# A change to a kernel

A Trainium2 kernel in raw Bass. Each change is traced through the code before it is run; then its result is given, and at the end why.

## The inputs

From the reference program:

~~~python
D_MODEL = 1024
BATCH = 1
SEQ = 512
DEPTH = 2
N_MIXERS = 2
N_LAYERS_A = (DEPTH + 1) // 2
N_LAYERS_B = DEPTH // 2
EPS = 1e-6
N_MOD = 6
MLA_HEADS = 16
Q_LORA = 512
KV_LORA = 256
QK_NOPE = 64
QK_ROPE = 32
V_HEAD = 64
ROPE_THETA = 10000.0
Q_BLOCK = 128
MASK_VALUE = -1e30
GDN_HEADS = 8
GDN_DK = 128
GDN_DV = 128
CONV_K = 4
CHUNK = 64
D_FF = 2816
N_EXPERTS = 8
TOP_K = 2
D_FF_EXPERT = 1408
MLA_IN = Q_LORA + KV_LORA + QK_ROPE
GDN_QKV = 2 * GDN_HEADS * GDN_DK + GDN_HEADS * GDN_DV
GDN_IN = GDN_QKV + GDN_HEADS * GDN_DV + 2 * GDN_HEADS
DEPTH_2 = 1
HEAD_DIM = 64
N_BRANCHES = 4
BRANCH_WIDTH = 256
RWKV_HEADS = 4
RWKV_WIDTH = RWKV_HEADS * HEAD_DIM
RWKV_DECAY_RANK = 64
RWKV_ICL_RANK = 64
RWKV_GATE_RANK = 128
RWKV_DECAY_SCALE = 0.606531
RWKV_LN_EPS = 64e-5
RWKV_COLS = 3 * RWKV_WIDTH + RWKV_DECAY_RANK + RWKV_ICL_RANK + RWKV_GATE_RANK
DIL_PATTERNS = ((128, 1), (512, 4), (2048, 16))
DIL_GROUPS = 3
DIL_HEADS_PER_GROUP = 4
DIL_QKV = DIL_HEADS * HEAD_DIM
def setup_inputs(seed=0):
    out = dict(first_inputs(seed))
    for name, value in second_inputs(seed + 1).items():
        if name != "x":
            out[name + "_2"] = value
    return out
def setup_inputs(seed=0):
    import zlib
    import numpy as np
    out = dict(_drawn_inputs(seed))
    spreads = {}
    factors = {'mla_q_norm': 6.69}
    for name, (base, spread) in spreads.items():
        noise = np.random.default_rng([zlib.crc32(name.encode()), seed]).standard_normal(out[name].shape)
        drawn = base * np.exp(spread * noise) if base else spread * noise
        out[name] = __import__('jax').numpy.asarray(drawn.astype(out[name].dtype))
    for name, factor in factors.items():
        out[name] = (out[name] * factor).astype(out[name].dtype)
    return out
~~~

## The kernel

This version passes the check below. Parts that the changes do not touch are left out, as marked.

~~~python
import math
from contextlib import ExitStack
import numpy as np
import concourse.bass as bass
from concourse import mybir
F32 = mybir.dt.float32
F32R = mybir.dt.float32r
I32 = mybir.dt.int32
ALU = mybir.AluOpType
ACT = mybir.ActivationFunctionType
AX = mybir.AxisListType.X
S = 512
P = 128
NEG = -1e30
FE = 1408
TILES = [-(-min(512, 1024 // (r + 1)) // 128) for r in range(8)]
BASE = [128 * sum(TILES[:r]) for r in range(8)]
ROWS = 128 * sum(TILES)
FEW = [3, 2, 1, 1, 1, 1, 1, 1]
DIL = [(128, 1), (512, 4), (2048, 16)]
def pieces(K, M):
    out, off = [], 0
    KB, MB = K // P, M // P
    for m0 in range(0, MB, 2):
        mw = min(2, MB - m0)
        step = -(-KB // -(-KB // 8))
        for k0 in range(0, KB, step):
            kc = min(step, KB - k0)
            out.append((off, k0, kc, m0, mw))
            off += P * kc * mw * P
    return out
def pack(w):
    K, M = w.shape
    out = []
    for _, k0, kc, m0, mw in pieces(K, M):
        blk = w[k0 * P:(k0 + kc) * P, m0 * P:(m0 + mw) * P]
        out.append(blk.reshape(kc, P, mw * P).transpose(1, 0, 2).reshape(-1))
    return np.concatenate(out)
def fm(v):
    return np.asarray(v).reshape(-1, P).T
def bc(v):
    v = np.asarray(v).reshape(1, -1)
    return np.broadcast_to(v, (P, v.shape[1]))
def interleave(a, b):
    K = a.shape[0]
    return np.stack([a.reshape(K, -1, P), b.reshape(K, -1, P)], axis=2).reshape(K, -1)
def slopes(n):
    return 2.0 ** (-8.0 * np.arange(1, n + 1) / n)
def tables():
    p = np.arange(P)[:, None]
    rel = p - (np.arange(512)[None, :] - 384)
    out = [np.where(rel >= 0, 0.0, NEG)]
    sl = slopes(12).reshape(3, 4)
    for g, (win, d) in enumerate(DIL):
        ok = (rel >= 0) & (rel % d == 0) & (rel <= win)
        for h in range(4):
            out.append(np.where(ok, -sl[g, h] * rel * 64.0 ** 0.5, NEG))
    for h in range(4):
        out.append(np.where(rel >= 0, -slopes(4)[h] * rel * 32.0 ** 0.5, NEG))
    return np.ascontiguousarray(np.stack(out).astype(np.float32))
def constants():
    i, j = np.arange(P)[None, :], np.arange(P)[:, None]
    c = {}
    c["ident"] = np.eye(P)
    c["ones"] = np.ones((P, P))
    c["tri"] = (j <= i) * 1.0
    same = (i // 64) == (j // 64)
    c["tri64"] = ((j <= i) & same) * 1.0
    c["blk64"] = same * 1.0
    for s in (1, 2, 4, 8, 16, 32, 64):
        c[f"lev{s}"] = -1.0 * ((i // (2 * s) == j // (2 * s)) & ((i // s) % 2 == 1) & ((j // s) % 2 == 0))
    c["mneg"] = np.where(j <= i, 0.0, NEG)
    c["up_s"] = ((j < i) & same) * 1.0
    c["up_i"] = ((j <= i) & same) * 1.0
    c["up_n"] = ((j <= i) & same) * -1.0
    c["hsel"] = np.stack([np.arange(P) < 64, np.arange(P) >= 64], axis=1) * 1.0
    half = 16
    inv = (np.float32(10000.0) ** (-np.arange(half, dtype=np.float32) / np.float32(half)))
    c["inv"] = np.tile(inv, 8).reshape(P, 1)
    c["sgn"] = np.where((np.arange(P) // 16) % 2 == 0, -1.0, 1.0).reshape(P, 1)
    c["e6"] = np.full((P, 1), 1e-6)
    c["e5"] = np.full((P, 1), 1e-5)
    c["e64"] = np.full((P, 1), 64e-5)
    c["tiny"] = np.full((P, 1), 1e-24)
    c["lnq"] = np.full((P, 1), -0.5 * math.log(128.0))
    c["rank"] = np.broadcast_to(8.0 - np.arange(8), (P, 8))
    c["io8"] = np.broadcast_to(np.arange(8), (P, 8))
    c["lim"] = np.broadcast_to(128 * np.array(FEW), (P, 8))
    c["base"] = np.broadcast_to(np.array(BASE), (P, 8))
    return {k: np.asarray(v, np.float32) for k, v in c.items()}
PRM = [("ab0", 48), ("ab1", 48), ("c", 8), ("nm0", 8), ("nm1", 8), ("nf0", 8), ("nf1", 8), ("qn", 4), ("kvn", 2),
       ("cw", 96), ("alog", 8), ("dtb", 8), ("on", 1), ("fin", 8), ("wr", 64),
       ("mpre", 8), ("mpost", 8), ("fpre", 8), ("fpost", 8), ("gb", 32), ("mu", 8), ("w0", 2), ("a0", 2),
       ("kk", 2), ("ka", 2), ("rk", 2), ("wup", 256), ("gup", 256), ("lng", 256), ("lnb", 256),
       ("lam", 128), ("sub", 64), ("dw", 62), ("dwb", 2), ("clg", 2), ("clb", 2)]
def params(a):
    f = lambda n: np.asarray(a[n])
    v = {}
    v["ab0"], v["ab1"] = fm(f("ada_b")[0]), fm(f("ada_b")[1])
    v["c"] = fm(f("c"))
    v["nm0"], v["nm1"] = fm(f("norm_mix")[0]), fm(f("norm_mix")[1])
    v["nf0"], v["nf1"] = fm(f("norm_ffn")[0]), fm(f("norm_ffn")[1])
    v["qn"], v["kvn"] = fm(f("mla_q_norm")), fm(f("mla_kv_norm"))
    v["cw"] = f("gdn_conv_w")[0].reshape(4, 24, P).transpose(2, 1, 0).reshape(P, 96)
    v["alog"], v["dtb"] = bc(f("gdn_a_log")), bc(f("gdn_dt_bias"))
    v["on"] = fm(f("gdn_out_norm"))
    v["fin"] = fm(f("final_norm"))
    v["wr"] = f("moe_w_router")[0].reshape(8, P, 8).transpose(1, 0, 2).reshape(P, 64)
    for n, k in (("mpre", "norm_mix_pre_2"), ("mpost", "norm_mix_post_2"), ("fpre", "norm_ffn_pre_2"),
                 ("fpost", "norm_ffn_post_2"), ("gb", "gate_bias_2"), ("mu", "rwkv_mu_2"), ("w0", "rwkv_w0_2"),
                 ("a0", "rwkv_a0_2"), ("kk", "rwkv_k_k_2"), ("ka", "rwkv_k_a_2"), ("rk", "rwkv_r_k_2"),
                 ("dwb", "conv_dw_b_2"), ("clg", "conv_ln_g_2"), ("clb", "conv_ln_b_2")):
        v[n] = fm(f(k))
    v["wup"] = np.concatenate([f("rwkv_w_up_2")[0], f("rwkv_a_up_2")[0]], axis=0)
    v["gup"] = f("rwkv_g_up_2")[0]
    v["lng"], v["lnb"] = bc(f("rwkv_ln_g_2")), bc(f("rwkv_ln_b_2"))
    v["lam"] = bc(np.concatenate([f("diff_lam_q1_2")[0], f("diff_lam_k1_2")[0], f("diff_lam_q2_2")[0], f("diff_lam_k2_2")[0]]))
    v["sub"] = bc(f("diff_subln_g_2"))
    v["dw"] = f("conv_dw_w_2")[0].reshape(31, 2, P).transpose(2, 1, 0).reshape(P, 62)
    return np.concatenate([v[n].reshape(P, w) for n, w in PRM], axis=1)
def weights(a):
    f = lambda n: np.asarray(a[n])
    w = {}
    wi = f("mla_w_in")[0]
    kr = wi[:, 768:800]
    krs = np.concatenate([kr[:, 16:], kr[:, :16]], axis=1)
    w["win"] = np.concatenate([wi[:, :768], kr, krs, kr, krs], axis=1)
    qb = f("mla_w_qb")[0].reshape(512, 16, 96)
    rope = qb[:, :, 64:]
    swap = np.concatenate([rope[:, :, 16:], rope[:, :, :16]], axis=2)
    w["wq"] = np.concatenate([part[:, g:g + 2].reshape(512, -1) for g in range(0, 16, 2) for part in (qb[:, :, :64], rope, swap)], axis=1)
    kvb = f("mla_w_kvb")[0].reshape(256, 16, 128)
    for g in range(8):
        w[f"wk{g}"] = kvb[:, 2 * g:2 * g + 2, :64].reshape(256, 128)
    w["wv"] = kvb[:, :, 64:].reshape(256, 1024)
    w["wo"] = f("mla_w_out")[0]
    gu, dn = f("ffn_w_gate_up")[0], f("ffn_w_down")[0]
    for e in range(2):
        sl = slice(e * FE, (e + 1) * FE)
        w[f"gu0_{e}"] = interleave(gu[:, :2816][:, sl], gu[:, 2816:][:, sl])
        w[f"dn0_{e}"] = dn[sl]
    w["gin"] = f("gdn_w_in")[0][:, :4096]
    w["go"] = f("gdn_w_out")[0]
    w["gba"] = np.concatenate([f("gdn_w_in")[0][:, 4096:], np.zeros((1024, 112), np.float32)], axis=1)
    w2 = f("w_in_2")[0]
    w["rw"] = w2[:, 0:1024]
    w["dqk"] = w2[:, 1024:1024 + 1536]
    w["dv"] = w2[:, 2560:3328]
    w["fqk"] = w2[:, 3328:3840]
    w["fv"] = w2[:, 3840:4096]
    w["cv"] = interleave(w2[:, 4096:4352], w2[:, 4352:4608])
    gate = w2[:, 4608:].reshape(1024, 4, 8, P)
    w["gt"] = gate.transpose(0, 2, 1, 3).reshape(1024, 4096)
    wb = f("w_branch_2")[0].reshape(4, 256, 8, P)
    w["wb"] = wb.transpose(1, 2, 0, 3).reshape(256, 4096)
    w["wo2"] = f("w_out_2")[0]
    g2, u2, d2 = f("ffn_w_gate_2")[0], f("ffn_w_up_2")[0], f("ffn_w_down_2")[0]
    for e in range(2):
        sl = slice(e * FE, (e + 1) * FE)
        w[f"gu2_{e}"] = interleave(g2[:, sl], u2[:, sl])
        w[f"dn2_{e}"] = d2[sl]
    ada = f("ada_w")
    for i in range(2):
        w[f"ada{i}"] = ada[i]
    w = {k: pack(v) for k, v in w.items()}
    gu = f("moe_w_gate_up")[0]
    w["gu1"] = np.concatenate([pack(interleave(gu[e, :, :FE], gu[e, :, FE:])) for e in range(8)])
    w["dn1"] = np.concatenate([pack(f("moe_w_down")[0][e]) for e in range(8)])
    return w
WSHAPE = {"win": (1024, 896), "wq": (512, 2048), "wv": (256, 1024), "wo": (1024, 1024),
          "gin": (1024, 4096), "go": (1024, 1024), "gba": (1024, 128), "rw": (1024, 1024), "dqk": (1024, 1536), "dv": (1024, 768),
          "fqk": (1024, 512), "fv": (1024, 256), "cv": (1024, 512), "gt": (1024, 4096), "wb": (256, 4096),
          "wo2": (1024, 1024), "ada0": (1024, 6144), "ada1": (1024, 6144)}
for _g in range(8):
    WSHAPE[f"wk{_g}"] = (256, 128)
for _l, _n in ((0, 2), (1, 8), (2, 2)):
    for _e in range(_n):
        WSHAPE[f"gu{_l}_{_e}"] = (1024, 2 * FE)
        WSHAPE[f"dn{_l}_{_e}"] = (FE, 1024)
class Core:
    def __init__(self, nc):
        self.nc = nc
        self.eng = {"p": nc.tensor, "a": nc.scalar, "v": nc.vector, "g": nc.gpsimd, "s": nc.sync}
        self.sem = {n: nc.alloc_semaphore("s_" + n) for n in "pavg"}
        self.n = {n: 0 for n in "pavg"}
        self.seen = {n: {} for n in "pavgs"}
        self.dsem = [nc.alloc_semaphore(f"s_d{i}") for i in range(120)]
        self.dn = [0] * 120
        self.side = 0
        self.di = {"hw": 0, "sw": 0}
        for i, s in enumerate(self.dsem):
            self.sem[f"d{i}"] = s
        self.deferred = []
    def wait(self, e, toks):
        for t in toks:
            if t is None:
                continue
            if isinstance(t, list):
                self.wait(e, t)
                continue
            s, v = t
            if self.seen[e].get(s, 0) < v:
                self.eng[e].wait_ge(self.sem[s], v)
                self.seen[e][s] = v
    def op(self, e, fn, toks):
        self.wait(e, toks)
        fn(self.eng[e]).then_inc(self.sem[e], 1)
        self.n[e] += 1
        return (e, self.n[e])
    def v(self, fn, *toks):
        return self.op("v", fn, toks)
    def a(self, fn, *toks):
        return self.op("a", fn, toks)
    def g(self, fn, *toks):
        return self.op("g", fn, toks)
    def mm(self, out, lhsT, rhs, start, stop, *toks, inc=False):
        self.wait("p", toks)
        m = self.nc.tensor.matmul(out, lhsT, rhs, start=start, stop=stop, skip_group_check=True)
        if inc:
            m.then_inc(self.sem["p"], 1)
            self.n["p"] += 1
            return ("p", self.n["p"])
        return None
    def tr(self, out, in_, ident, *toks, inc=False):
        self.wait("p", toks)
        m = self.nc.tensor.transpose(out, in_, ident)
        if inc:
            m.then_inc(self.sem["p"], 1)
            self.n["p"] += 1
            return ("p", self.n["p"])
        return None
    def counter(self, e):
        kind = "sw" if e == "g" else "hw"
        i = self.di[kind] % 20 + (20 if e == "g" else 0) + 40 * self.side
        self.di[kind] += 1
        if self.dn[i]:
            self.wait(e, [(f"d{i}", self.dn[i])])
        return i
    def dma(self, e, out, in_, *toks):
        self.wait(e, toks)
        i = self.counter(e)
        self.eng[e].dma_start(out, in_).then_inc(self.dsem[i], 16)
        self.dn[i] += 16
        return (f"d{i}", self.dn[i])
    def dma_rows(self, out, in_, rows, scatter, *toks):
        self.wait("g", toks)
        i = self.counter("g")
        at = bass.IndirectOffsetOnAxis(rows, 0)
        d = self.nc.gpsimd.indirect_dma_start(out, at, in_, None) if scatter else self.nc.gpsimd.indirect_dma_start(out, None, in_, at)
        d.then_inc(self.dsem[i], 16)
        self.dn[i] += 16
        return (f"d{i}", self.dn[i])
    def last(self):
        return [(n, self.n[n]) for n in "pavg" if self.n[n]]
    def barrier(self):
        toks = self.last()
        for e in "pavg":
            self.wait(e, toks)
        return toks
    def branch(self, flag, yes, no, keep, rings):
        assert not self.deferred
        start = (dict(self.n), {e: dict(m) for e, m in self.seen.items()}, keep.state(),
                 [[(s, list(s.free)) for s in r.slots] for r in rings])
        reg = self.nc.values_load(flag, min_val=0, max_val=1)
        ends = []
        for side, (guard, body) in enumerate(((lambda: self.nc.If(reg), yes), (self.nc.Else, no)), 1):
            n, seen, weights, slots = start
            self.n, self.seen = dict(n), {e: dict(m) for e, m in seen.items()}
            keep.restore(weights)
            for r, ss in zip(rings, slots):
                r.slots = [s for s, _ in ss]
                for s, f in ss:
                    s.done(*f)
            self.side = side
            with guard():
                body()
                self.barrier()
                if side == 2:
                    for e in "pavg":
                        left = ends[0][0][e] - self.n[e]
                        assert left >= 0
                        while left:
                            step = min(left, 128)
                            self.eng[e].sem_inc(self.sem[e], step)
                            left -= step
            ends.append((dict(self.n), self.seen, keep.state()))
        self.side = 0
        self.n = ends[0][0]
        self.seen = {e: {s: min(v, ends[1][1][e][s]) for s, v in m.items() if s in ends[1][1][e]} for e, m in ends[0][1].items()}
        toks = self.last()
        keep.join(ends[0][2], ends[1][2], toks)
        for r in rings:
            for s in r.slots:
                s.done(*toks)
        return toks
    def flush(self):
        todo, self.deferred = self.deferred, []
        for f in todo:
            f()
class Slot:
    def __init__(self, ap):
        self.ap = ap
        self.free = []
        self.busy = False
    def done(self, *toks):
        self.free = list(toks)
        self.busy = False
class Ring:
    def __init__(self, aps):
        self.slots = [Slot(a) for a in aps]
    def take(self):
        for i, s in enumerate(self.slots):
            if not s.busy:
                self.slots.append(self.slots.pop(i))
                s.busy = True
                return s
        raise AssertionError("ring is full")
    @staticmethod
    def quarter(slots):
        r = Ring([s.ap[:, c:c + P] for s in slots for c in range(0, 512, P)])
        for i, s in enumerate(r.slots):
            s.free = slots[i // 4].free
        return r
NST = 3
class Weights:
    def __init__(self, k, dram, st, wh, wl, items):
        self.k, self.dram = k, dram
        self.known = items is not None
        self.items = list(items) if self.known else []
        self.st, self.wh, self.wl = st, wh, wl
        self.sem = [k.nc.alloc_semaphore(f"s_w{i}") for i in range(NST)]
        for i, s in enumerate(self.sem):
            k.sem[f"w{i}"] = s
        self.parts = {n: pieces(*s) for n, s in WSHAPE.items()}
        self.sfree = [[] for _ in range(NST)]
        self.hfree = [[] for _ in range(2)]
        self.pos = 0
        self.loaded = 0
        self.nsplit = 0
        self.split = {}
        self.dtok = {}
        self.order = {}
        self.given = set(range(-NST, 0))
        self.expert = None
        self.load()
    def state(self):
        return (self.pos, self.loaded, self.nsplit, dict(self.order), set(self.given), dict(self.split), list(self.sfree), list(self.hfree),
                dict(self.dtok), len(self.items))
    def restore(self, s):
        self.pos, self.loaded, self.nsplit = s[0:3]
        self.order, self.given, self.split = dict(s[3]), set(s[4]), dict(s[5])
        self.sfree, self.hfree, self.dtok = list(s[6]), list(s[7]), dict(s[8])
        if not self.known:
            del self.items[s[9]:]
    def join(self, a, b, toks):
        assert a[0:5] == b[0:5] and a[8:] == b[8:] and a[5].keys() == b[5].keys()
        self.split = {i: (hi, lo, [toks] * len(wt)) for i, (hi, lo, wt) in self.split.items()}
        self.sfree = [toks for _ in self.sfree]
        self.hfree = [toks for _ in self.hfree]
    def size(self, i):
        name, n, _ = self.items[i]
        _, _, kc, _, mw = self.parts[name][n]
        return kc, mw
    def load(self):
        while self.loaded < len(self.items) and self.loaded - NST in self.given:
            if self.expert is None and self.items[self.loaded][0][:3] in ("gu1", "dn1"):
                break
            self.loaded += 1
            self.start(self.loaded - 1)
    def start(self, i):
        name, n, _ = self.items[i]
        off, _, kc, _, mw = self.parts[name][n]
        w = kc * mw * P
        self.k.wait("s", self.sfree[i % NST])
        if name[:3] in ("gu1", "dn1"):
            src = self.dram[name[:3]].rearrange("(e f) -> e f", e=8)[bass.DynSlice(self.expert[int(name[4:])], 1), off:off + P * w]
            src = src.rearrange("e (p n) -> (e p) n", p=P)
        else:
            src = self.dram[name][off:off + P * w].rearrange("(p n) -> p n", p=P)
        self.k.nc.sync.dma_start(self.st[:, i % NST, 0:w], src).then_inc(self.sem[i % NST], 16)
        self.dtok[i] = (f"w{i % NST}", 16 * (i // NST + 1))
    def experts(self, ids, tok):
        self.k.wait("s", [tok])
        self.expert = [self.k.nc.values_load(ids[0:1, r:r + 1], engines=[mybir.EngineType.SP], min_val=0, max_val=7) for r in range(8)]
        self.load()
    def prepare(self, i):
        if i >= len(self.items) or i in self.split or self.items[i][2] or i >= self.loaded:
            return
        kc, mw = self.size(i)
        w, b = kc * mw * P, self.nsplit % 2
        self.nsplit += 1
        self.order[i] = b
        wt = []
        for k0, k1 in ((0, (kc + 1) // 2), ((kc + 1) // 2, kc)):
            c = slice(k0 * mw * P, k1 * mw * P)
            src, hi, lo = self.st[:, i % NST, c], self.wh[:, b, c], self.wl[:, b, c]
            th = self.k.a(lambda e: e.activation(hi, src, ACT.Copy), self.dtok[i], self.hfree[b])
            tl = self.k.v(lambda e: e.tensor_tensor(lo, src, hi.bitcast(F32), ALU.subtract), th, self.hfree[b])
            wt += [[th, tl]] * (k1 - k0)
        self.split[i] = (self.wh[:, b, 0:w], self.wl[:, b, 0:w], wt)
        self.sfree[i % NST] = wt[-1]
        self.given.add(i)
        self.load()
    def take(self, name, n, raw=False):
        i = self.taken = self.pos
        self.pos += 1
        if not self.known:
            self.items.append((name, n, raw))
            self.load()
        assert self.items[i] == (name, n, raw), (self.items[i], name, n)
        kc, mw = self.size(i)
        v = lambda ap: ap.rearrange("p (k m) -> p k m", k=kc)
        if raw:
            nxt = next((j for j in range(i + 1, min(i + NST, len(self.items))) if not self.items[j][2]), None)
            if nxt is not None:
                self.prepare(nxt)
            return v(self.st[:, i % NST, 0:kc * mw * P]), None, [self.dtok[i]]
        self.prepare(i)
        nxt = next((j for j in range(i + 1, min(i + NST, len(self.items))) if not self.items[j][2]), None)
        if nxt is not None:
            self.prepare(nxt)
        hi, lo, tk = self.split[i]
        return v(hi), v(lo), tk
    def done(self, tok, i=None):
        i = self.taken if i is None else i
        if self.items[i][2]:
            self.sfree[i % NST] = [tok]
            self.given.add(i)
            self.load()
        else:
            self.hfree[self.order[i]] = [tok]
class Build:
    def __init__(self, nc, d, items=None, stop=99):
        self.nc, self.d, self.items, self.stop = nc, d, items, stop
        self.k = Core(nc)
        self.names = 0
        self.pinned = None
    def sb(self, shape, dt=F32, stack=None, side="left"):
        self.names += 1
        t = self.nc.sbuf_tensor(f"t{self.names}", shape, dt, side=side)
        return (stack or self.top).enter_context(t)
    def run(self):
        with ExitStack() as top:
            self.top = top
            self.setup()
            self.body()
    def setup(self):
        k, nc, d = self.k, self.nc, self.d
        self.banks = Ring([self.top.enter_context(nc.psum_tensor(f"ps{i}", [P, 512], F32)) for i in range(8)])
        n = sum(w for _, w in PRM)
        prm = self.sb([P, n])
        cst = constants()
        cw = sum(v.shape[1] for v in cst.values())
        ct = self.sb([P, cw])
        st = self.sb([P, NST, 2048])
        wh = self.sb([P, 2, 2048], F32R)
        wl = self.sb([P, 2, 2048], F32R)
        self.x = self.sb([P, 8, 512])
        self.mod = [self.sb([P, 48]) for _ in range(2)]
        self.col = self.sb([P, 64])
        self.sq = self.sb([P, 512])
        self.sqn, self.sqt, self.sqfree, self.sqlate = 0, None, [], None
        self.part = Ring([self.sb([P, 256])[:, :] for _ in range(2)])
        self.modbank = None
        self.prm, o = {}, 0
        for name, w in PRM:
            self.prm[name] = prm[:, o:o + w]
            o += w
        o = 0
        self.cst = {}
        for name, v in cst.items():
            self.cst[name] = ct[:, o:o + v.shape[1]]
            o += v.shape[1]
        self.post = k.dma("a", self.sq[:, :].bitcast(I32), d["pos"])
        t1 = k.dma("a", ct[:, :], d["cst"])
        t0 = k.dma("a", prm[:, :], d["prm"])
        t2 = k.dma("a", self.x[:, :, :], d["x"].rearrange("(p k n) -> p k n", p=P, k=8))
        self.prmt = [t0, t1]
        for e in "pavg":
            k.wait(e, [t1])
        self.xtok = [[t2]] * 8
        self.w = Weights(k, d, st, wh, wl, self.items)
    def c(self, n):
        return self.cst[n]
    def gemm(self, name, ids, X, xt, evac):
        for _ in self.gemm_steps(name, ids, X, xt, evac):
            pass
    def gemm_steps(self, name, ids, X, xt, evac):
# ... lines 489 to 491 left out
        KB = WSHAPE[name][0] // P
# ... lines 493 to 536 left out
    def ada(self, i, n):
        for _ in self.ada_steps(i, n):
            pass
    def ada_end(self, i, c, b, p):
        sl = slice(8 * c, 8 * c + 8)
        dst = self.mod[i][:, sl]
        u = self.k.v(lambda e: e.tensor_tensor(dst, b.ap[:, 0:8], self.prm[f"ab{i}"][:, sl], ALU.add), p)
        b.done(u)
        self.mt[i][c] = u
# ... lines 546 to 562 left out
        def sums():
            for m in range(2):
                p = k.mm(b.ap[:, 2 * o + m:2 * o + m + 1], r.ap[:, m * P:(m + 1) * P], self.c("ones")[:, 0:1], True, True, t, b.free,
                         inc=m == 1)
            r.done(p)
            if o == 3:
                self.ada_end(i, c, b, p)
        k.deferred.append(sums)
        yield
    def ada_many(self, todo):
        for i, n in todo:
            yield from self.ada_steps(i, n)
    def stats(self):
        return {"acc": None, "tok": None}
    def square(self, st, src, tok, ring):
        k = self.k
        r = ring.take()
        t = k.a(lambda e: e.activation(r.ap, src, ACT.Square), tok, r.free)
        if st["acc"] is None:
            st["acc"], st["tok"] = r, t
        else:
            acc = st["acc"].ap
            st["tok"] = k.v(lambda e: e.tensor_tensor(acc, acc, r.ap, ALU.add), t, st["tok"])
            r.done(st["tok"])
    def total(self, st, lhsT=None):
        b = self.banks.take()
        p = self.k.mm(b.ap[:, :], lhsT if lhsT is not None else self.c("ones"), st["acc"].ap, True, True, st["tok"], b.free, inc=True)
        st["acc"].done(p)
        return b, p
    def square_pe(self, bank, m, ring):
        k = self.k
        r = ring.take()
        t = k.a(lambda e: e.activation(r.ap, self.x[:, m, :], ACT.Square), self.xtok[m], r.free)
        p = k.mm(bank.ap[:, :], self.c("ones"), r.ap, m == 0, m == 7, t, bank.free if m == 0 else [], inc=True)
        r.done(p)
        return bank, p
# ... lines 599 to 612 left out
    def xsum(self):
        if self.sqlate:
            (r, t), self.sqlate = self.sqlate, None
            self.sqt = self.k.v(lambda e: e.tensor_tensor(self.sq[:, :], self.sq[:, :], r.ap, ALU.add), t, self.sqt)
            r.done(self.sqt)
    def x_stats(self):
        slot = Slot(self.sq[:, :])
        p = self.total({"acc": slot, "tok": self.sqt})
        self.sqfree = slot.free
        return p
    def rstd(self, st, D, eps, dst, *toks, bias=None):
        k = self.k
        b, p = st if isinstance(st, tuple) else self.total(st)
        t = k.a(lambda e: e.activation(dst, b.ap[:, :], ACT.Ln, bias=self.c(eps), scale=1.0 / D), p, *toks)
        b.done(t)
        if bias is None:
            return k.a(lambda e: e.activation(dst, dst, ACT.Exp, scale=-0.5), t)
        return k.a(lambda e: e.activation(dst, dst, ACT.Exp, scale=-0.5, bias=bias), t)
    def split(self, dst, n, src, tok, *free):
        k = self.k
        h, l = dst[0][:, n, :], dst[1][:, n, :]
        th = k.a(lambda e: e.activation(h, src, ACT.Copy), tok, *free)
        tl = k.v(lambda e: e.tensor_tensor(l, src, h.bitcast(F32), ALU.subtract), tok, th, *free)
        return [th, tl]
# ... lines 637 to 639 left out
        def low(m, r, part, th):
            h, l = dst[0][:, m, :], dst[1][:, m, :]
            if part is None:
                tl = k.v(lambda e: e.tensor_tensor(l, r.ap, h.bitcast(F32), ALU.subtract), th, free)
            else:
                tl = k.v(lambda e: e.scalar_tensor_tensor(l, r.ap, part, h.bitcast(F32), ALU.add, ALU.subtract), th, free)
            r.done(tl)
            out.append([th, tl])
# ... lines 648 to 670 left out
    def mod_gain(self, i, which, norm, toks):
        k = self.k
        sc = self.mod[i][:, 8 * which + 8:8 * which + 16]
        o = (i * 2 + (which > 0)) * 8
        dst = self.col[:, o:o + 8]
        return dst, k.v(lambda e: e.scalar_tensor_tensor(dst, sc, 1.0, self.prm[norm], ALU.add, ALU.mult), toks)
    def pin(self, name):
        if self.pinned != name:
            self.nc.scalar.preload_act_table_set(name)
        self.pinned = name
    def attend(self, units, bufs, scale, fill=None, N=None):
        k = self.k
        st = {}
        N = N or len(units)
        def scores(n):
            segs, _, waits = units[n]
            W = sum(sg[1].shape[1] for sg in segs)
# ... lines 688 to 782 left out
            def evac2(m0, bank, toks):
                for m, b, t in zip(range(m0, m0 + 2), bank, toks):
                    if e_ == n - 1:
                        t = k.v(lambda e: e.tensor_tensor(acc[:, m, :], acc[:, m, :], b.ap[:, :], ALU.add), t, acct[m])
                        last(m, t)
                    elif e_ == 0:
                        t = k.v(lambda e: e.tensor_copy(acc[:, m, :], b.ap[:, :]), t)
                    else:
                        t = k.v(lambda e: e.tensor_tensor(acc[:, m, :], acc[:, m, :], b.ap[:, :], ALU.add), t, acct[m])
                    b.done(t)
                    acct[m] = t
# ... lines 794 to 797 left out
    def lower(self, A, n, ring, levels, tok, ident_b, out, after=None):
        k = self.k
        w = n * P
        T, TT = ring.take(), ring.take()
# ... lines 802 to 812 left out
        for s in levels[1:]:
            B = ring.take()
# ... lines 815 to 842 left out
    def together(self, parts, n, apart, fill=None):
        live, todo, rounds = [], list(parts), 0
        while live or todo:
            if todo and len(live) < n and rounds % apart == 0:
                live.append(todo.pop(0))
            live = [g for g in live if next(g, self) is not self]
            rounds += 1
            if fill:
                fill(rounds)
    def body(self):
        k = self.k
        d = self.d
        self.cond = self.sb([P, 8])
        self.mt = [[None] * 6, [None] * 6]
        self.zeroed = []
        for n, part in enumerate([self.mla, self.ffn0, self.gdn, self.moe, self.branches, self.ffn2]):
            if self.stop > n:
                part()
        toks = [k.dma("s", d["out"].rearrange("(p k n) -> p k n", p=P, k=8)[:, m, :], self.x[:, m, :], self.xtok[m])
                for m in range(8)]
        k.wait("s", toks + self.zeroed)
    def residual(self, i, which, ring, scale=1.0):
        g = self.mod[i][:, 8 * which:8 * which + 8]
        k = self.k
        def add(m, src, tok):
            t = k.v(lambda e: e.scalar_tensor_tensor(self.x[:, m, :], src, g[:, m:m + 1], self.x[:, m, :], ALU.mult, ALU.add),
                    tok, self.xtok[m], self.mt[i][which])
            self.xtok[m] = [t]
            self.xsq(m, ring, scale(m) if callable(scale) else scale)
            return t
        return add
    def mla(self):
        k = self.k
        with ExitStack() as ph:
            X = (self.sb([P, 8, 512], F32R, ph, "right"), self.sb([P, 8, 512], F32R, ph, "right"))
            V = self.sb([P, 4, 1024], stack=ph)
            O = self.sb([P, 4, 1024], stack=ph)
# ... lines 880 to 917 left out
            cos, sin = cs[:, 0, :], cs[:, 1, :]
            for e in "pavg":
                k.wait(e, self.prmt)
            self.condt = k.a(lambda e: e.activation(self.cond[:, :], self.prm["c"], ACT.Silu))
# ... lines 922 to 959 left out
            XK = (X[0][:, 4:6, :], X[1][:, 4:6, :])
# ... lines 961 to 964 left out
            def evac_v(c0, t, b, tok):
                dst = V[:, t, c0:c0 + 256]
                tk = k.a(lambda e: e.activation(dst, b.ap[:, 0:256], ACT.Copy), tok)
                b.done(tk)
                vt[(c0 // 256, t)] = tk
# ... lines 970 to 993 left out
                def evac_k(m0, bank, toks):
                    b, t = bank[0], toks[0]
                    for h in range(2):
                        t1 = k.a(lambda e: e.activation(k2[h].ap[0:64, :], b.ap[64 * h:64 * h + 64, :], ACT.Copy), t, k2[h].free)
                        tk[h].append(t1)
                    b.done(t1)
                    for h in range(2):
                        tk[h].append(turned)
# ... lines 1002 to 1010 left out
                        def emit(b, z, rl, t, hh=hh, i=i):
                            dst = O[:, i, hh * 64:hh * 64 + 64]
                            t = k.v(lambda e: e.tensor_scalar(dst, b.ap[:, 0:64], rl, None, ALU.mult), z, t, free_o)
                            ot[(hh, i)] = t
                            return t
# ... lines 1016 to 1055 left out
            def evac_o(m0, bank, toks):
                for m, b, t in zip(range(m0, m0 + 2), bank, toks):
                    b.done(add(m, b.ap[:, :], t))
            self.gemm("wo", range(4), X, yt, evac_o)
            k.barrier()
    def ffn_space(self, ph):
        X = (self.sb([P, 8, 512], F32R, ph, "right"), self.sb([P, 8, 512], F32R, ph, "right"))
        H = (self.sb([P, 11, 512], F32R, ph), self.sb([P, 11, 512], F32R, ph))
        acc = self.sb([P, 8, 512], stack=ph)
        tmp = Ring([self.sb([P, 512], stack=ph)[:, :] for _ in range(6)])
        rs = self.sb([P, 512], stack=ph)[:, :]
        return X, H, acc, tmp, rs
    def ffn0(self):
        k = self.k
        with ExitStack() as ph:
# ... lines 1071 to 1081 left out
            def between():
                turn[0] += 1
                n = len(self.zeroed)
                if n < len(blank):
                    table, a0 = blank[n]
                    self.zeroed.append(k.dma("a", table[a0:a0 + P, :], self.d["zero"]))
                if left and turn[0] % 3 != 0:
                    self.ada(*left.pop(0))
            self.ffn(0, X, ht, 2, acc, H, tmp, None, lambda m, t: add(m, acc[:, m, :], t), between)
            while len(self.zeroed) < len(blank):
                between()
            k.barrier()
    def gdn(self):
        k = self.k
        c3 = lambda ap: ap.rearrange("p (c i) -> p c i", c=4)
        with ExitStack() as ph:
# ... lines 1098 to 1107 left out
            X = (self.sb([P, 8, 512], F32R, xs, "right"), self.sb([P, 8, 512], F32R, xs, "right"))
# ... lines 1109 to 1140 left out
            def evac_ba(m0, bank, toks):
                r = tmp.take()
                t = k.a(lambda e: e.activation(r.ap[0:16, :], bank[0].ap[0:16, :], ACT.Copy), toks[0], r.free)
                bank[0].done(t)
                b = self.banks.take()
                for i in range(4):
                    p = k.tr(b.ap[:, 16 * i:16 * i + 16], r.ap[0:16, i * P:(i + 1) * P], self.c("ident")[0:16, 0:16], t, b.free, inc=i == 3)
                r.done(p)
                t = k.v(lambda e: e.tensor_copy(gt3[:, :, :], b.ap[:, 0:64].rearrange("p (c n) -> p c n", c=4)), p)
                b.done(t)
                part.append(t)
# ... lines 1152 to 1167 left out
            ctop.close()
            k.barrier()
            xs.close()
            with ExitStack() as sc:
# ... lines 1172 to 1188 left out
                def head(h):
# ... lines 1190 to 1235 left out
                    A = ak.ap
# ... lines 1237 to 1250 left out
                    def after():
                        tks = k.g(lambda e: e.tensor_tensor(c3(A), c3(kF), of(4), ALU.mult), tkt, ksct, ("g", k.n["g"]))
                        kt2.extend([tks, k.g(lambda e: e.tensor_tensor(c3(kF), c3(kF), of(7), ALU.mult), tks, bgt)])
# ... lines 1254 to 1268 left out
                    S = [slot.ap[:, n * P:(n + 1) * P] for n in range(2)]
# ... lines 1270 to 1308 left out
                def fill(n):
                    next(rest, None)
                    if n % 2:
                        next(rest, None)
# ... lines 1313 to 1328 left out
                k.flush()
                k.barrier()
                tmp.slots = [r for r in tmp.slots if r not in more]
            t = k.a(lambda e: e.activation(sm(8), sm(8), ACT.Ln, bias=self.c("e6"), scale=1.0 / 128))
            t = k.a(lambda e: e.activation(sm(8), sm(8), ACT.Exp, scale=-0.5), t)
            X = (self.sb([P, 8, 512], F32R, ph, "right"), self.sb([P, 8, 512], F32R, ph, "right"))
# ... lines 1335 to 1344 left out
                ty = k.v(lambda e: e.scalar_tensor_tensor(r.ap, b.ap[:, :], self.prm["on"], sz[:, h, :], ALU.mult, ALU.mult), p, zt2[h], r.free)
# ... lines 1346 to 1350 left out
            def evac_o(m0, bank, toks):
                for m, b, t in zip(range(m0, m0 + 2), bank, toks):
                    b.done(add(m, b.ap[:, :], t))
            self.gemm("go", range(4), X, yt, evac_o)
            k.barrier()
    def moe(self):
        k = self.k
        hs, ys = self.d["hrows"], self.d["yrows"]
        with ExitStack() as ph:
            X = (self.sb([P, 8, 512], F32R, ph, "right"), self.sb([P, 8, 512], F32R, ph, "right"))
# ... lines 1361 to 1369 left out
            H = (self.sb([P, 11, 512], F32R, mid), self.sb([P, 11, 512], F32R, mid))
# ... lines 1371 to 1380 left out
            def norm(m):
                r = tmp.take()
                g, sh = gain[:, m:m + 1], shift[:, m:m + 1]
                if m % 2:
                    t = k.g(lambda e: e.tensor_tensor(r.ap, self.x[:, m, :], rs, ALU.mult), self.xtok[m], rt, r.free)
                    t = k.a(lambda e: e.activation(r.ap, r.ap, ACT.Identity, scale=g, bias=sh), t, gt)
                else:
                    t = k.v(lambda e: e.scalar_tensor_tensor(r.ap, self.x[:, m, :], g, rs, ALU.mult, ALU.mult), self.xtok[m], rt, gt, r.free)
                    t = k.v(lambda e: e.tensor_scalar(r.ap, r.ap, sh, None, ALU.add), t)
                normed[m] = (r, t)
# ... lines 1391 to 1418 left out
            def first(src, mx, cand, pick, t):
                t = k.v(lambda e: e.tensor_reduce(mx, s3(src), AX, ALU.max), t)
                t = k.v(lambda e: e.tensor_tensor(s3(cand), s3(src), wide(mx), ALU.is_equal), t)
                t = k.v(lambda e: e.tensor_tensor(s3(cand), s3(cand), rank, ALU.mult), t)
                t = k.v(lambda e: e.tensor_reduce(m3, s3(cand), AX, ALU.max), t)
                t = k.v(lambda e: e.tensor_tensor(s3(pick), s3(cand), wide(m3), ALU.is_equal), t)
                return k.v(lambda e: e.scalar_tensor_tensor(s3(pick), s3(cand), 0.0, s3(pick), ALU.is_gt, ALU.mult), t)
# ... lines 1426 to 1481 left out
                def fetch(r):
                    for t in range(tiles[r]):
                        o = rows.take()
                        a0 = BASE[r] + t * P
                        got[(r, t)] = (o, k.dma("g", o.ap, hs[a0:a0 + P, :], sent, o.free))
# ... lines 1487 to 1511 left out
                    def turn(j, o, tk):
                        b = self.banks.take()
                        for t in range(n):
                            p = k.tr(b.ap[:, t * P:(t + 1) * P], o[t // 2].ap[:, 256 + (t % 2) * P:384 + (t % 2) * P], self.c("ident"), tk[t // 2], b.free,
                                     inc=t == n - 1)
                        for q in o:
                            q.done(p)
                        h, l = (part[:, j, 0:n * P] for part in H)
                        th = k.a(lambda e: e.activation(h, b.ap[:, 0:n * P], ACT.Copy), p)
                        tl = k.v(lambda e: e.tensor_tensor(l, b.ap[:, 0:n * P], h.bitcast(F32), ALU.subtract), th)
                        b.done(tl)
                        ht[j] = [th, tl]
# ... lines 1524 to 1602 left out
            self.pin("natural_log_exp_and_others")
            k.barrier()
    def middle(self, rs, gain):
        k = self.k
# ... lines 1607 to 1617 left out
        def finish(toks):
            for m in range(8):
                u = k.v(lambda e: e.scalar_tensor_tensor(self.x[:, m, :], self.x[:, m, :], fin[:, m:m + 1], one, ALU.mult, ALU.mult),
                        t1, toks[m], self.xtok[m])
                self.xtok[m] = [u]
            self.sqfree = [u]
        return t, tg, finish
    def branches(self):
        k = self.k
        with ExitStack() as ph:
            xs = ph.enter_context(ExitStack())
            X = (self.sb([P, 8, 512], F32R, xs, "right"), self.sb([P, 8, 512], F32R, xs, "right"))
            Y = []
            yt = [None] * 8
            with ExitStack() as s:
# ... lines 1633 to 1636 left out
                ht = self.norm_split(self.x, self.xtok, rs, [rt, tg], gain, None, X, [], tmp, tg)
                k.barrier()
            finish(ht)
            space = lambda: Y.append((self.sb([P, 2, 512], F32R, ph), self.sb([P, 2, 512], F32R, ph)))
# ... lines 1641 to 1650 left out
    def to_rows(self, src, toks, Y, yt, base):
        k = self.k
        for m in range(2):
            b = self.banks.take()
            for i in range(4):
                t = k.tr(b.ap[:, i * P:(i + 1) * P], src[:, i, m * P:(m + 1) * P], self.c("ident"), toks, b.free, inc=i == 3)
            o = self.split(Y, m, b.ap[:, :], t)
            b.done(*o)
            yt[base + m] = o
    def rwkv(self, X, ht, Y, yt):
        k = self.k
        with ExitStack() as ph:
            gF = self.sb([P, 2, 512], stack=ph)
            AR = self.sb([P, 2, 2, 512], stack=ph)
            BK = self.sb([P, 2, 2, 512], stack=ph)
# ... lines 1666 to 1677 left out
            def evac(m0, bank, toks):
                for m, b, t in zip(range(m0, m0 + 2), bank, toks):
                    pd, r = pads.take(), tmp.take()
                    t = k.a(lambda e: e.activation(pd.ap[:, 4:516], b.ap[:, :], ACT.Copy), t, pd.free, zt)
                    b.done(t)
                    t = k.g(lambda e: e.tensor_tensor(r.ap, pd.ap[:, 3:515], pd.ap[:, 4:516], ALU.subtract), t, r.free)
                    t = k.v(lambda e: e.scalar_tensor_tensor(mix[:, m, :], r.ap, self.prm["mu"][:, m:m + 1], pd.ap[:, 4:516], ALU.mult, ALU.add), t)
                    pd.done(t)
                    r.done(t)
                    mt[m] = t
# ... lines 1688 to 1773 left out
            b.done(t)
            k.barrier()
            front.close()
            with ExitStack() as sc:
                QB, QK = self.sb([P, 4, 512], stack=sc), self.sb([P, 4, 512], stack=sc)
                WF = self.sb([P, 2, 512], stack=sc)
                U = self.sb([P, 4, 256], stack=sc)
# ... lines 1781 to 1787 left out
                for h in range(4):
# ... lines 1789 to 1797 left out
                    A = ring.take()
# ... lines 1799 to 1835 left out
                self.together([solve(h) for h in range(4)], 3, 2)
                k.barrier()
                ring = Ring([space[:, n, :] for n in range(2, 6)])
                mu = self.sb([P, 4, 2, 4], stack=sc)
# ... lines 1840 to 1859 left out
                O = U
# ... lines 1861 to 1918 left out
                for m in range(2):
# ... lines 1920 to 1926 left out
                    r.done(*yt[m])
                k.barrier()
    def dilated(self, X, ht, Y, yt):
        k = self.k
        with ExitStack() as ph:
            qk = self.sb([P, 12, 512], stack=ph)
            V = self.sb([P, 4, 768], stack=ph)
            tab = [self.sb([P, 2, 512], stack=ph) for _ in range(2)]
            O = self.sb([P, 4, 256], stack=ph)
# ... lines 1936 to 1940 left out
            def evac(m0, bank, toks):
                for m, b, t in zip(range(m0, m0 + 2), bank, toks):
                    qt[m] = k.a(lambda e: e.activation(qk[:, m, :], b.ap[:, :], ACT.Copy), t)
                    b.done(qt[m])
            self.gemm("dqk", range(6), X, ht, evac)
            vt = []
            def evac_v(c0, t, b, tok):
                dst = V[:, t, c0:c0 + 256]
                tk = k.a(lambda e: e.activation(dst, b.ap[:, 0:256], ACT.Copy), tok)
                b.done(tk)
                vt.append(tk)
# ... lines 1952 to 1954 left out
            def load(h, *free):
                tb = [near[h % 2], tab[h % 2][:, 0, :], tab[h % 2][:, 1, :]]
                return tb, [k.dma("a", tb[g], self.d["tab"][1 + 4 * g + h][:, 512 - tb[g].shape[1]:512], *free) for g in range(3)]
# ... lines 1958 to 1971 left out
                    def emit(b, z, rl, t, i=i, h=h):
                        dst = O[:, i, h * 64:h * 64 + 64]
                        t = k.v(lambda e: e.tensor_scalar(dst, b.ap[:, 0:64], rl, None, ALU.mult), z, t)
                        ot.append(t)
                        return t
# ... lines 1977 to 1979 left out
            def fill(n, at):
                if at == 2 and n in (3, 7):
                    h = n // 4 + 2
                    tables[h] = load(h, ("v", k.n["v"]))
                    head(h)
            self.attend(units, {"s": sb2, "pt": pts, "cols": cols, "tabt": None, "ahead": 1}, 64.0 ** -0.5, fill, 16)
            self.to_rows(O, ot, Y, yt, 2)
            k.barrier()
    def diff(self, X, ht, Y, yt, taps):
        k = self.k
        linit = 0.8 - 0.6 * math.exp(-0.3 * 0)
        with ExitStack() as ph:
            qk = self.sb([P, 4, 512], stack=ph)
            V = self.sb([P, 4, 256], stack=ph)
            tab = self.sb([P, 4, 512], stack=ph)
            O = self.sb([P, 4, 256], stack=ph)
# ... lines 1996 to 2012 left out
            def evac(m0, bank, toks):
                for m, b, t in zip(range(m0, m0 + 2), bank, toks):
                    qt[m] = k.a(lambda e: e.activation(qk[:, m, :], b.ap[:, :], ACT.Copy), t)
                    b.done(qt[m])
            self.gemm("fqk", range(2), X, ht, evac)
            vt = []
            def evac_v(c0, t, b, tok):
                tk = k.a(lambda e: e.activation(V[:, t, :], b.ap[:, 0:256], ACT.Copy), tok)
                b.done(tk)
                vt.append(tk)
# ... lines 2023 to 2033 left out
                        def emit(b, z, rl, t, i=i, h=h, mp=mp):
                            dst = O[:, i, h * 64:h * 64 + 64]
                            if mp == 0:
                                t = k.v(lambda e: e.tensor_scalar(dst, b.ap[:, 0:64], rl, None, ALU.mult), z, t)
                            else:
                                t = k.v(lambda e: e.tensor_tensor(rl, rl, nlam, ALU.mult), t, tl)
                                t = k.v(lambda e: e.scalar_tensor_tensor(dst, b.ap[:, 0:64], rl, dst, ALU.mult, ALU.add), z, t, otok[(h, i)])
                            otok[(h, i)] = t
                            return t
                        units.append(([seg], emit, [qt, vt]))
            def fill(n, at):
                if at:
                    next(taps, None)
# ... lines 2047 to 2056 left out
            self.to_rows(O, t, Y, yt, 4)
            k.barrier()
    def conformer_in(self, X, ht, ph):
        k = self.k
# ... lines 2061 to 2066 left out
        def evac(m0, bank, toks):
            m = m0 // 2
            r = tmp.take()
            t = k.a(lambda e: e.activation(r.ap, bank[1].ap[:, :], ACT.Sigmoid), toks[1], r.free)
            bank[1].done(t)
            t = k.v(lambda e: e.tensor_tensor(pad[m][:, 32:544], bank[0].ap[:, :], r.ap, ALU.mult), t, toks[0])
            bank[0].done(t)
            r.done(t)
            ready[m] = t
        self.gemm("cv", range(2), X, ht, evac)
        self.pin("natural_log_exp_and_others")
        def steps():
            for m in range(2):
                dw = lambda j: self.prm["dw"][:, 31 * m + j:31 * m + j + 1]
                t = k.v(lambda e: e.tensor_scalar(y[:, m, :], pad[m][:, 2:514], dw(0), self.prm["dwb"][:, m:m + 1], ALU.mult, ALU.add), ready[m], zt)
                yield
                for j in range(1, 31):
                    t = k.v(lambda e: e.scalar_tensor_tensor(y[:, m, :], pad[m][:, 2 + j:514 + j], dw(j), y[:, m, :], ALU.mult, ALU.add), t)
                    yield
                tk[m] = t
        return y, tmp, steps(), tk
    def conformer(self, y, tmp, taps, tk, Y, yt):
# ... lines 2089 to 2091 left out
        with ExitStack() as ph:
# ... lines 2093 to 2108 left out
            for m in range(2):
# ... lines 2110 to 2113 left out
                u.done(*yt[6 + m])
            k.barrier()
    def merge(self, X, ht, Y, yt, xs):
        k = self.k
        with ExitStack() as s:
            M = (self.sb([P, 8, 512], F32R, s), self.sb([P, 8, 512], F32R, s))
# ... lines 2120 to 2127 left out
                    def evac_g(m0, bank, toks):
                        for j, (b, t) in enumerate(zip(bank, toks)):
                            n = 2 * h + j
                            r = tmp.take()
                            t = k.a(lambda e: e.activation(r.ap, b.ap[:, :], ACT.Sigmoid, bias=self.prm["gb"][:, n * 8 + m:n * 8 + m + 1]), t, r.free)
                            b.done(t)
                            gates.append((r, t))
# ... lines 2135 to 2158 left out
            st = self.stats()
            k.barrier()
            xs.close()
            acc = self.sb([P, 8, 512], stack=s, side="right")
            ytk = [None] * 8
            def evac(m0, bank, toks):
                for m, b, t in zip(range(m0, m0 + 2), bank, toks):
                    ytk[m] = k.v(lambda e: e.tensor_copy(acc[:, m, :], b.ap[:, :]), t)
                    b.done(ytk[m])
                    self.square(st, acc[:, m, :], ytk[m], tmp)
# ... lines 2169 to 2173 left out
            for m in range(8):
# ... lines 2175 to 2178 left out
                self.xs = self.square_pe(total, m, tmp)
            k.barrier()
    def ffn2(self):
        k = self.k
# ... lines 2183 to 2190 left out
            def last(m, t):
                self.square(st, acc[:, m, :], t, tmp)
# ... lines 2193 to 2201 left out
def arrays(a):
    out = {}
    out["x"] = np.ascontiguousarray(np.asarray(a["x"])[0].reshape(S, 8, P).transpose(2, 1, 0)).reshape(-1)
    out["prm"] = np.ascontiguousarray(params(a))
    out["cst"] = np.ascontiguousarray(np.concatenate(list(constants().values()), axis=1))
    out["tab"] = tables()
    out["zero"] = np.zeros((P, 1024), np.float32)
    out["pos"] = np.ascontiguousarray(bc(np.asarray(a["positions"])[0]))
    out.update(weights(a))
    return out
def program(nc, ins, items=None, stop=99):
    d = {n: nc.dram_tensor("in_" + n, v.shape, mybir.dt.from_np(v.dtype), kind="ExternalInput").ap() for n, v in ins.items()}
    d["hrows"] = nc.dram_tensor("hrows", (ROWS, 1024), F32).ap()
    d["yrows"] = nc.dram_tensor("yrows", (ROWS, 1024), F32).ap()
    d["out"] = nc.dram_tensor("out_0", (P * 8 * S,), F32, kind="ExternalOutput").ap()
    b = Build(nc, d, items, stop)
    b.run()
    return b.w.items
def kernel(**inputs):
    import concourse.bacc as _bacc
    from concourse.bass_utils import run_bass_kernel_spmd as _run
    ins = arrays(inputs)
    items = program(_bacc.Bacc("TRN2", target_bir_lowering=False, num_devices=1), ins)
    nc = _bacc.Bacc("TRN2", target_bir_lowering=False, num_devices=1)
    program(nc, ins, items)
    r = _run(nc, [{"in_" + n: v for n, v in ins.items()}], core_ids=[0])
    out = r.results[0]["out_0"]
    return np.ascontiguousarray(out.reshape(P, 8, S).transpose(2, 1, 0)).reshape(1, S, 1024)
~~~

## The check

Each version is built for the chip and then run in the instruction-level simulator with its race detector on. The run must end, and the outputs must be finite and agree with the reference within bounds. A version can fail by a data race, a semaphore race, a deadlock, NaN or inf, wrong values, a read of memory that it has not written, or a refusal by the build. The simulator fills memory that was never written with NaN and refuses most reads of bytes that still belong to an earlier tile.

## Change 1, to the kernel above

~~~diff
--- before.py
+++ after.py
@@ -254,7 +254,7 @@
         return [(n, self.n[n]) for n in "pavg" if self.n[n]]
     def barrier(self):
         toks = self.last()
-        for e in "pavg":
+        for e in "avg":
             self.wait(e, toks)
         return toks
     def branch(self, flag, yes, no, keep, rings):
~~~

### Trace

1. The diff has one hunk, in `Core.barrier`: `for e in "pavg"` becomes `for e in "avg"`. `toks = self.last()` is unchanged and still lists p, a, v and g counts. Scalar, Vector and Pool still wait for all four; TensorE no longer waits for anything there, and `seen["p"]` is no longer raised. No buffer, bank, shape or index changes. Every caller is touched: the phase ends, the middle barriers in gdn, branches, rwkv and merge, and `branch`.

2. Can an SBUF buffer be rewritten while a matmul still reads it? SBUF writers are a, v, g and DMAs. At the end of `mla`, `k.barrier()` makes a, v and g wait for `("p", n)`. TensorE has no SBUF write port. A DMA issued through "a" or "g" follows that engine's wait. The WAR side closes on `toks` still carrying p.

3. Can TensorE overwrite a PSUM bank before it is evacuated? `total` passes `b.free`; `square_pe` passes `bank.free if m == 0`; `to_rows` passes `b.free`, with `b.done(*o)` naming both evacuators. `Ring.quarter` copies `slots[i // 4].free`. Those tokens are independent of the barrier. With `seen["p"]` lower, `wait` only emits more explicit waits, so the printed bank uses are ordered.

4. Can TensorE read SBUF operands early? The printed reads name their producers: `total` has `st["tok"]`, `square_pe` has `t`, `to_rows` has `toks`, `evac_ba` has `t`, and the ada `sums` has `t`. Constants are covered in setup by `k.wait(e, [t1])` for all of "pavg", and parameters in `mla` by `self.prmt`. A wait on a later v token also covers earlier v work, because VectorE's queue is FIFO and its semaphore counts completions. The rwkv stage after `self.together(...)` and its barrier, the gdn head, `solve` and `lower` have their matmul lines left out. Whether a token is omitted there cannot be read, so that place remains open.

5. `branch` loads a flag with `self.nc.values_load(flag, ...)`, with no wait of its own. Which wait orders TensorE's read of that flag lies in the caller, whose lines are left out. This also remains open.

6. The end of each `branch` side runs `body()` and then `self.barrier()`. On side 2 the code then loops over "pavg" and issues `self.eng[e].sem_inc(self.sem[e], step)` until the count equals side 1's. Take illustrative counts: p ends at 5000 on side 1 and 4700 on side 2. Then `left` is 300, issued as 128, 128 and 44 on `s_p`. Before the change, TensorE first waited for its own `("p", 4700)`, so every real matmul increment had landed before the padding.

7. After the change, what stands between the last matmuls and that padding on TensorE? Nothing printed: the wait was the only instruction there. The Trainium skill's PSUM page says sequencer-only instructions, semaphore operations included, wait only for earlier engine instructions to be dispatched, not completed. The padding may therefore reach `s_p` while the last matmuls still run.

8. Who waits on `s_p` then? Engines a, v and g wait for 4700 in the same barrier. With, say, 4690 real increments landed, the first step of 128 lifts the semaphore to 4818 and all three waits pass with ten increments outstanding. The same value can be met by matmul completions or by the padding. Evacuation waits on p near the end of the body can be met falsely in the same way.

9. Could `left` for p be zero? `assert left >= 0` makes side 1 the heavier side. The two bodies are left out, but expert tile counts (`TILES` against `FEW`) differ in row transposes and matmuls, so a positive p remainder is expected. The padding for a, v and g is still fenced, because each waits on its own count.

10. Does anything hang? Counts still agree at the join: `self.n = ends[0][0]`, and `seen` takes minima. Removing waits adds no cycle, so deadlock closes.

11. Weighing: the WAR and bank-reuse orders hold in the printed code. The printed fault is unfenced `sem_inc` on `s_p` beside outstanding matmul increments, with waits that either can meet. It needs side 2 to be taken with a p remainder. An unprinted token-less TensorE read after a middle barrier would be a data race, possibly met earlier in gdn, but no shown line establishes it. The forecast is a semaphore race at the end of the branch, with a data race the next likeliest result.

Verdict before the run: it fails with a semaphore race (chance of passing: 30 in 100).

### Result

The version failed with a semaphore race.

~~~text
SemaphoreRace: Activation (I-32391) waits for semaphore $100 s_p >= 994, which can be met by PE (I-32388) (incremented it to 994) and also by PE (I-32455) (incremented it to 1123), PE (I-32456) (incremented it to 1184): on hardware the wait may pass after either.
~~~

## Trying a fix

Steps 6 to 8 found this: Activation's wait for 994, met by PE I-32388, can also be met by padding I-32455 and I-32456, raising `s_p` from 995 by 128 and 61 to 1184. TensorE must wait for its own count before that padding.

~~~diff
--- before.py
+++ after.py
@@ -278,4 +278,5 @@
                 if side == 2:
                     for e in "pavg":
+                        self.wait(e, [(e, self.n[e])])
                         left = ends[0][0][e] - self.n[e]
                         assert left >= 0
~~~

TensorE now waits for its own last count on side 2, so both padding increments come after every increment that a wait in that body counted. Scalar, Vector and Pool already passed this wait, so they gain no instruction, and the totals still agree. The wait rests on matmuls issued earlier, so it adds no deadlock. The risk left is a TensorE access in unprinted lines that relied on a barrier and now races on data. Chance of passing: 72 in 100.

The patched version passed the check.

The pass confirms that TensorE's wait for its own count is enough here: its padding now follows the increments that the body's waits counted. That cures the fault and adds no wait on another engine. The barriers still leave TensorE out, so the change stands, apart from one wait for its own work at the end of side 2. The printed code shows no other padding to mend. The patched version was not run on a chip.

## Why change 1 failed

The rule comes from the message: a wait must not be one that different increments can meet. An increment that the wait did not count is safe when it is ordered after the wait, or after the increments that the wait counted. Before the change, TensorE's own wait in `self.barrier()` gave the second order.

A chip would be exposed too (not run): the Trainium skill's PSUM page lets semaphore operations go once earlier engine instructions are dispatched, so padding can land before matmuls finish and release a reader early.

The trace in hindsight. The forecast was right. Steps 6 to 8 decided it: padding on `s_p` with no wait before it on TensorE. The message bears out step 9's positive remainder, and step 8's remark that "The same value can be met by matmul completions or by the padding"; the reported wait is for 994, below the 995 at which the padding starts.

Step 7, "the wait was the only instruction there", is false: the removed loop pass issued up to four waits, for p, a, v and g. The pass shows that the waits on a, v and g were not needed before the padding.

Steps 4 and 5 rested on left-out lines. The patched version keeps `for e in "avg"`, so the doubts about middle barriers and the flag load, and step 11's second candidate, did not fail the check.

To carry over. When a wait is removed from a barrier, look for semaphore increments issued directly after it, such as padding that equalises branch counts, and check that the padding stays ordered after the increments that other engines' waits counted, or after those waits themselves. A wait by the issuing engine for its own outstanding increments gives the first order.
